# A change to a kernel

A Trainium2 kernel in Tile. Each change is traced through the code before it is run; then its result is given, and at the end why.

## The inputs

From the reference program:

~~~python
D_MODEL = 1024
BATCH = 1
SEQ = 1024
DEPTH = 1
DEC_BATCH = 8
DEC_SEQ = 4
PAST_LEN = 2048
PAGE_SIZE = 128
N_HEADS = 8
N_KV_HEADS = 2
HEAD_DIM = 64
GQA_GROUP = N_HEADS // N_KV_HEADS
ATTN_WIDTH = N_HEADS * HEAD_DIM
KV_WIDTH = N_KV_HEADS * HEAD_DIM
WINDOW = 128
CHUNK = 128
N_GATE_GROUPS = 4
GMLP_WIDTH = D_MODEL - ATTN_WIDTH
GROUP_CH = GMLP_WIDTH // N_GATE_GROUPS
PROJ_WIDTH = ATTN_WIDTH + 2 * KV_WIDTH + 2 * GMLP_WIDTH
D_FF = 2816
RMS_EPS = 1e-6
FFN_RESIDUAL = 0.5
kernel_name = "hymba_gmlp_swa_sink_macaron_step"
_first_inputs = setup_inputs
_narrow_inputs = setup_inputs
~~~

The reference program's inputs, by name, type and shape:

~~~text
x_prompt: float32 [1, 1024, 1024]
x_sample: float32 [8, 4, 1024]
cache_k: float32 [1, 8, 128, 2, 64]
cache_v: float32 [1, 8, 128, 2, 64]
ffn1_norm: float32 [1, 1024]
ffn1_w_gate: float32 [1, 1024, 2816]
ffn1_w_up: float32 [1, 1024, 2816]
ffn1_w_down: float32 [1, 2816, 1024]
mix_norm: float32 [1, 1024]
w_in: float32 [1, 1024, 1792]
attn_sinks: float32 [1, 8]
gmlp_v_norm: float32 [1, 4, 128]
gmlp_w_spatial: float32 [1, 4, 128, 128]
gmlp_b_spatial: float32 [1, 4, 128]
attn_out_norm: float32 [1, 512]
gmlp_out_norm: float32 [1, 512]
w_out: float32 [1, 1024, 1024]
ffn2_norm: float32 [1, 1024]
ffn2_w_gate: float32 [1, 1024, 2816]
ffn2_w_up: float32 [1, 1024, 2816]
ffn2_w_down: float32 [1, 2816, 1024]
final_norm: float32 [1024]
~~~

## The kernel

This version passes the check below. Parts that the changes do not touch are left out, as marked.

~~~python
from collections import deque
from contextlib import ExitStack
import numpy as np
import concourse.bass as bass
import concourse.tile as tile
from concourse import bacc, mybir
from concourse.bass_utils import run_bass_kernel_spmd
from concourse.masks import make_identity
F32 = mybir.dt.float32
F32R = mybir.dt.float32r
BF16 = mybir.dt.bfloat16
I32 = mybir.dt.int32
AF = mybir.ActivationFunctionType
ALU = mybir.AluOpType
AX = mybir.AxisListType
PSUM = bass.MemoryType.PSUM
D = 1024
NF = 22
NP = 11
NT = 1056
H = 528
PC = 264
T = [H, H]
T0 = [0, H]
HPIECES = [[(h, 0, PC), (h, PC, PC)] for h in range(2)]
DOUBLES = [list(range(p, min(p + 2, NP))) for p in range(0, NP, 2)]
NEG = 1.0e30
RATE = [0.5, 0.67, 0.7, 0.5]
ON_POOL = {0: (), 1: (), 2: (1, 4, 6)}
STEPS = [(1, 5, 0, 2), (1, 0, 1, 1), (1, 1, 1, 1)]
LAT = {"rstd": 9.0, "gate": 14.7, "qk": 12.5, "pt": 5.0, "gelu": 7.2, "squares": 7.6, "sample": 12, "burst": 6.5, "keys": 9.6, "norm": 6.5, "factors": 10}
GELU_A = 0.044715 ** 0.5
GELU_C = 0.7978845608028654
def build(nc, tc, ctx, A):
    dbl = ctx.enter_context(tc.tile_pool(name="dbl", bufs=30))
    gp = ctx.enter_context(tc.tile_pool(name="g", bufs=4))
    wp = ctx.enter_context(tc.tile_pool(name="w", bufs=8))
    cp = ctx.enter_context(tc.tile_pool(name="c", bufs=1))
    tp = ctx.enter_context(tc.tile_pool(name="tmp", bufs=9))
    sp = ctx.enter_context(tc.tile_pool(name="small", bufs=4))
    dram = ctx.enter_context(tc.tile_pool(name="dram", bufs=1, space=bass.MemoryType.DRAM))
    psum = ctx.enter_context(ExitStack())
    def psum_pool(banks):
        nonlocal ps
        psum.close()
        ps = psum.enter_context(tc.tile_pool(name=f"ps{banks}", bufs=8 // banks, space=PSUM, reuse_waits="tile"))
    ps = None
    psum_pool(1)
    V, S, G, PE = nc.vector, nc.scalar, nc.gpsimd, nc.tensor
    load = nc.sync.dma_start
    def dtile(nm, shape=(128, 2, H), dt=F32):
        return dbl.tile(list(shape), dt, tag="d", name=nm)
    def gtile(nm, shape=(128, 2, H)):
        return gp.tile(list(shape), F32, tag="g", name=nm)
    def tmp(nm, dt=F32):
        return tp.tile([128, H], dt, tag="tmp", name=nm)
    def pst(nm):
        return ps.tile([128, 512], F32, tag="ps", name=nm)
    def pst2(nm):
        t = ps.tile([128, 2, 512], F32, tag="ps", name=nm)
        return t[:, :, :PC]
    def halves(x):
        return x.rearrange("p (j n) -> p j n", j=2)
    def small(nm, n=4, p=128):
        return sp.tile([p, n], F32, tag=f"s_{nm}", name=nm, bufs=1 if nm[0] == "s" else 2 if nm[0] == "g" else 3)
    class Quad:
        def __init__(self, nm, n, dt=F32, t=None):
            self.t = t or [dtile(f"{nm}{i}", dt=dt) for i in range(n // 2)]
        def __call__(self, k, o, n):
            return self.t[k // 2][:, k % 2, o:o + n]
    ones = cp.tile([128, 128], F32, name="ones")
    V.memset(ones, 1.0)
    ident = cp.tile([128, 128], F32, name="ident")
    make_identity(nc, ident[:])
    gains = cp.tile([128, 44], F32, name="gains")
    rst = cp.tile([128, NT], F32, name="rst")
    def raw_load(src, n=1024):
        raw = wp.tile([128, 1024], F32, tag="raw", name="raw", bufs=6)
        load(raw[:, :n], src)
        return raw
    def wtile(nm, shape=(128, 2, 512)):
        return wp.tile(list(shape), F32R, tag="w", name=nm)
    def wload(src, lo_on=None):
        raw = raw_load(src)
        hi, lo = wtile("whi", (128, 1024)), wtile("wlo", (128, 1024))
        S.copy(hi, raw)
        (lo_on or V).tensor_sub(lo, raw, hi.bitcast(F32))
        return hi, lo
    def wsplit(src):
        w = wtile("wb")
        S.copy(w[:, 0], src)
        V.tensor_sub(w[:, 1], src, w[:, 0].bitcast(F32))
        return w
    def mm3(p, n, w, xh, xl, ks, o, wcol=lambda k: k * 128):
        last = 3 * len(ks) - 1
        for i, k in enumerate(ks):
            for j, (a, b) in enumerate(((0, xh), (0, xl), (1, xh))):
                c = wcol(k)
                PE.matmul(p[:, :n], lhsT=w[a][:, c:c + 128], rhs=b(k, o, n), start=(3 * i + j == 0), stop=(3 * i + j == last))
    def tiny_rsqrt(a, n):
        b, c = small("gr", 5)[:, :n], small("gt", 5)[:, :n]
        V.tensor_scalar(c.bitcast(I32), a.bitcast(I32), 1, None, op0=ALU.arith_shift_right)
# ... lines 103 to 109 left out
        V.scalar_tensor_tensor(a, c, 5.0, b, op0=ALU.add, op1=ALU.mult)
    def busy(n):
        pw = pst("warm")
        for _ in range(n):
            PE.matmul(pw[:, :128], lhsT=ones, rhs=ones, start=True, stop=True)
    def rstd(acc, o, n, mul, eps, put, last=None):
        full, rest = n // 128, n % 128
        nj = full + (rest > 0)
        p = pst("pn")
        terms = [acc] if last is None else [acc, last]
        for t, a in enumerate(terms):
            for j in range(nj):
                m = min(128, n - j * 128)
                PE.matmul(p[:m, j:j + 1], lhsT=a[:, o + j * 128:o + j * 128 + m], rhs=ones[:, 0:1], start=(t == 0 and (j == 0 or last is None)),
                          stop=(t == len(terms) - 1), skip_group_check=last is not None)
            if last is not None:
                busy(7 if t else 4)
        v = small("gv", 5)
        if rest:
            V.memset(v, 1.0)
            V.tensor_scalar(v[:rest, full:nj], p[:rest, full:nj], mul, eps, op0=ALU.mult, op1=ALU.add)
        V.tensor_scalar(v[:, :full], p[:, :full], mul, eps, op0=ALU.mult, op1=ALU.add)
        tiny_rsqrt(v[:, :nj], nj)
        yield 0.3, LAT["rstd"]
        p = pst("pr")
        for j in range(nj):
            m = min(128, n - j * 128)
            if j == 4:
                put(p, o)
                p = pst("pr2")
            PE.matmul(p[:, j % 4 * 128:j % 4 * 128 + m], lhsT=v[:m, j:j + 1].to_broadcast([m, 128]), rhs=ident[:m, :m], start=True, stop=True)
        put(p[:, :n] if nj <= 4 else p[:, :rest], o if nj <= 4 else o + 512)
        yield 1.0, 1
    def squares(acc, x, o, n, first, add=None, on=None):
        s = acc[:, o:o + n] if first else tmp("sq")[:, :n]
        if on is None:
            S.activation(s, x, AF.Square)
        else:
            on.tensor_mul(s, x, x)
        if not first:
            (add or G).tensor_add(acc[:, o:o + n], acc[:, o:o + n], s)
    class Prep:
        def __init__(self, X, g0, plan):
            self.X, self.g0, self.plan = X, g0, plan
            self.hi, self.lo, self.acc = [None] * 2, [None] * 2, [None] * 2
            self.units, self.wait, self.gen, self.known = [0, 0], [[], []], [None] * 2, [False] * 2
        def split(self, h, k):
            n = T[h]
            if self.hi[h] is None:
                self.hi[h] = Quad(f"xh{h}", 8, F32R)
                self.lo[h] = Quad(f"xl{h}", 8, F32R)
            x, hi = self.X[h](k, 0, n), self.hi[h](k, 0, n)
            g = gains[:, self.g0 + k:self.g0 + k + 1]
            i = S.activation(hi, x, AF.Copy, scale=g)
            V.scalar_tensor_tensor(self.lo[h](k, 0, n), x, g, hi.bitcast(F32), op0=ALU.mult, op1=ALU.subtract)
            return i
        def square(self, h, k, add=None, on=None):
            first = self.acc[h] is None
            if first:
                self.acc[h] = tmp("acc")
            squares(self.acc[h], self.X[h](k, 0, T[h]), 0, T[h], first, add, on)
        def chunk(self, h, k):
            self.split(h, k)
            self.square(h, k)
        def evac(self, h, fn):
            self.units[h] += 1
            self.wait[h].append(fn)
            for hh in self.plan.get(sum(self.units), ()):
                self.step(hh)
            for hh in range(2):
                if self.known[hh]:
                    for f in self.wait[hh]:
                        f()
                    self.wait[hh] = []
        def step(self, h):
            if self.gen[h] is None:
                self.gen[h] = self.factors(h)
            next(self.gen[h])
        def factors(self, h):
            def put(p, o):
                t = T0[h] + o
                S.copy(rst[:, t:t + p.shape[-1]], p)
            g = rstd(self.acc[h], 0, T[h], 1.0 / D, 1e-6, put)
            yield next(g)
            y = next(g)
            self.known[h] = True
            yield y
    def rs(h, o, n):
        return rst[:, T0[h] + o:T0[h] + o + n]
    class Blocks:
        def __init__(self, src, parts=None):
            self.w, self.src, self.s = {}, src, None
            if parts is None:
                self.r1, self.r2 = raw_load(src[:, :1024]), raw_load(src[:, 1024:])
            else:
                self.r1, self.r2 = (wp.tile([128, 1024], F32, tag="raw", name="raw", bufs=6) for _ in range(2))
                self.load(*parts)
        def load(self, *parts):
            for q in parts:
                load((self.r1, self.r2)[q // 2][:, q % 2 * 512:q % 2 * 512 + 512], self.src[:, q * 512:(q + 1) * 512])
        def plain(self, *which):
            for k in which:
                self.w[k] = wsplit(self.blocks()[k])
            return self.w
        def sums(self):
            b = self.blocks()
            for dst, x in (("22", "21"), ("21", "11"), ("11", "22"), ("12", "11")):
                V.tensor_add(b[dst], b[dst], b[x])
            return {"s1": b["22"], "s3": b["21"], "s2": b["11"], "s4": b["12"]}
        def __getitem__(self, nm):
            if nm not in self.w:
                if nm[0] == "s" and self.s is None:
                    self.s = self.sums()
                self.w[nm] = wsplit(self.s[nm] if nm[0] == "s" else self.blocks()[{"a": "11"}.get(nm, nm)])
            return self.w[nm]
        def blocks(self):
            return {"22": self.r1[:, :512], "11": self.r1[:, 512:], "21": self.r2[:, :512], "12": self.r2[:, 512:]}
    def operands(X, g0):
        b = {(i, j): [X[j].t[2 * i + kk] for kk in range(2)] for i in range(2) for j in range(2)}
        out = {}
        def norm(i, j):
            for kk in range(2):
                for c in range(2):
                    x, k = b[i, j][kk][:, c], 4 * i + 2 * kk + c
                    V.scalar_tensor_tensor(x, x, gains[:, g0 + k:g0 + k + 1], rs(j, 0, H), op0=ALU.mult, op1=ALU.mult)
        def split(nm, src):
            out[nm] = []
            for kk in range(2):
                hi, lo = dtile("th", dt=F32R), dtile("tl", dt=F32R)
                S.copy(hi, src[kk])
                V.tensor_sub(lo, src[kk], hi.bitcast(F32))
                out[nm].append((hi, lo))
        def each(f):
            for kk in range(2):
                f(kk)
        b11, b12, b21, b22 = b[0, 0], b[0, 1], b[1, 0], b[1, 1]
        def build(nm):
            if nm == "a":
                norm(0, 0)
            elif nm == "s1":
                norm(0, 1)
                each(lambda kk: V.tensor_sub(b11[kk], b11[kk], b12[kk]))
            elif nm == "s2":
                norm(1, 1)
                each(lambda kk: V.scalar_tensor_tensor(b11[kk], b11[kk], -1.0, b22[kk], op0=ALU.mult, op1=ALU.subtract))
            elif nm == "s3":
                each(lambda kk: V.tensor_sub(b12[kk], b22[kk], b12[kk]))
            elif nm == "12":
                norm(1, 0)
            elif nm == "22":
                each(lambda kk: V.scalar_tensor_tensor(b21[kk], b11[kk], -1.0, b21[kk], op0=ALU.mult, op1=ALU.subtract))
            split(nm, {"a": b11, "s1": b11, "s2": b11, "s3": b12, "s4": b22, "12": b21, "22": b21}[nm])
        return out, build
    ORDER = ["a", "s2", "s3", "s1", "s4", "22", "12"]
    SUMS = [3, 4, 6, 7, 8, 10, 12, 14, 15, 16, 18]
    PLAIN = {"22": 0, "a": 512, "12": 1536}
    def ffn(X, P, wgu, wd, residual, first, done, tail):
        ht = {nm: dram.tile([128, NP, H], F32, name=f"ht_{nm}") for nm in ORDER}
        ws = {nm: dram.tile([128, NP, 512], F32, name=f"ws_{nm}") for nm in ("s1", "s2", "s3", "s4")}
        def put_away(p, ga, gb):
            b11, b12, b21, b22 = ga[:, 1], ga[:, 0], gb[:, 1], gb[:, 0]
            m1, m2, t4 = tmp("m1"), tmp("m2"), tmp("t4")
            V.tensor_sub(m1, b11, b12)
            V.tensor_add(m2, b22, m1)
            V.tensor_sub(t4, m2, b21)
            V.tensor_sub(b12, b22, b12)
            for nm, x in (("a", b11), ("s4", b22), ("12", b21), ("s1", m1), ("s2", m2), ("22", t4), ("s3", b12)):
                load(ht[nm][:, p, :], x)
        plan = deque((nm, q) for nm in ORDER for q in DOUBLES)
        loaded, have = deque(), deque()
        rest = deque((h, i) for j in (0, 2) for h in (1, 0) for i in (j, j + 1))
        def fetch(n):
            for nm, q in [plan.popleft() for _ in range(min(n, len(plan)))]:
                n, p0 = len(q), q[0]
                raw, t = wp.tile([128, 1024], F32, tag="raw", name="raw", bufs=6), dtile("ht")
                src = ws[nm][:, p0:p0 + n, :] if nm in ws else wd[p0:p0 + n, :, PLAIN[nm]:PLAIN[nm] + 512].rearrange("p k n -> k p n")
                tc.keep_in_program_order(load(t[:, :n], ht[nm][:, p0:p0 + n, :]))
                tc.keep_in_program_order(load(raw[:, :n * 512].rearrange("p (a n) -> p a n", a=n), src))
                loaded.append((n, raw, t))
        def split(n):
            for n, raw, t in [loaded.popleft() for _ in range(min(n, len(loaded)))]:
                th, tl = dtile("hh", dt=F32R), dtile("hl", dt=F32R)
                if tail and not plan and len(loaded) < 2:
                    wh, wl = (gp.tile([128, 1024], F32R, tag="g", name=x) for x in ("whg", "wlg"))
                else:
                    wh, wl = wtile("whi", (128, 1024)), wtile("wlo", (128, 1024))
                S.copy(wh[:, :n * 512], raw[:, :n * 512])
                V.tensor_sub(wl[:, :n * 512], raw[:, :n * 512], wh[:, :n * 512].bitcast(F32))
                S.copy(th[:, :n], t[:, :n])
                V.tensor_sub(tl[:, :n], t[:, :n], th[:, :n].bitcast(F32))
                have.append([((wh, th, i), (wh, tl, i), (wl, th, i)) for i in range(n)])
        def reload():
            if rest:
                h, i = rest.popleft()
                if type(X[h]) is Quad:
                    X[h] = [None] * 4
                X[h][i] = dtile(f"x{h}{i}")
                tc.keep_in_program_order(load(X[h][i], residual(i, h)))
        def sum_down(p):
            for nm, x in Blocks(wd[p]).sums().items():
                load(ws[nm][:, p, :], x)
        ga, gb = gtile("ga"), gtile("gb")
        raws = [dtile(f"raw_up{i}") for i in range(2)]
        def products(stage, w, h):
            tiles = [(row, j, pst("pg")) for row in range(2) for j in range(2)]
            for k in range(8):
                for half in P.plan.get((stage, k), ()):
                    P.step(half)
                for row, j, p in tiles:
                    wk, c = w[f"{row + 1}{k // 4 + 1}"], k % 4 * 128
                    for i, (a, b) in enumerate(((0, P.hi), (0, P.lo), (1, P.hi))):
                        PE.matmul(p[:, :PC], lhsT=wk[:, a, c:c + 128], rhs=b[h](k, j * PC, PC), start=(k == 0 and i == 0), stop=(k == 7 and i == 2))
            for row, j, p in tiles:
                S.copy(((ga, gb) if stage % 2 == 0 else raws)[row][:, h, j * PC:(j + 1) * PC], p[:, :PC])
        for h in range(2):
            for i in range(2):
                products(2 * h + i, first[i], h)
        psum_pool(2)
        def finish_pair0():
            r = rst.rearrange("p (h n) -> p h n", h=2)
            for g, u in zip((ga, gb), raws):
                V.tensor_mul(g, g, r)
                S.activation(g, g, AF.Silu)
                V.tensor_mul(g, g, r)
                V.tensor_mul(g, g, u)
            return ga, gb
        B, build = operands(X, P.g0)
        units = [(p, m) for p in range(1, NP) for m in range(2)]
        W, st = {}, {}
        def prepare(n):
            if n < len(units):
                W[n] = Blocks(wgu[units[n]])
                for nm in ("a", "12", "22", "s2", "s1", "s3", "s4"):
                    W[n][nm]
        def mm(ps_, n, nm, start):
            w, b = W[n][nm], B[nm]
            for j in range(2):
                for kk in range(4):
                    for i, (a, c) in enumerate(((0, 0), (0, 1), (1, 0))):
                        PE.matmul(ps_[:, j], lhsT=w[:, a, kk * 128:(kk + 1) * 128], rhs=b[kk // 2][c][:, kk % 2, j * PC:(j + 1) * PC],
                                  start=(start and kk == 0 and i == 0), stop=(kk == 3 and i == 2), skip_group_check=True)
        def keep(nm, p):
            t = tmp(nm)
            S.copy(halves(t), p)
            return t
        def begin(n):
            if n < len(units):
                st[n] = pst2("pa")
                mm(st[n], n, "a", True)
        G_ = {1: (gtile("ga"), gtile("gb"))}
        def first_two():
            ga, gb = G_[1]
            for n in range(2):
                W[n] = Blocks(wgu[units[n]])
            a, c, b, t = [None] * 2, [None] * 2, [None] * 2, {}
            def both(nm, ps_, start):
                build(nm)
                for n in range(2):
                    if start:
                        ps_[n] = pst2("pa")
                    mm(ps_[n], n, nm, start)
            def save(nm, dst):
                S.copy(halves(dst), a[0])
                t[nm] = keep(nm, a[1])
            def result(ps_, dst, nm, neg=False):
                V.tensor_add(halves(dst), ps_[0], halves(dst))
                S.activation(dst, dst, AF.Silu, scale=-1.0 if neg else 1.0)
                x = tmp("x")
                V.tensor_add(halves(x), ps_[1], halves(t[nm]))
                if neg:
                    V.scalar_tensor_tensor(dst, x, -1.0, dst, op0=ALU.mult, op1=ALU.mult)
                else:
                    V.tensor_mul(dst, x, dst)
            both("a", a, True)
            save("s", ga[:, 0])
            both("12", b, True)
            result(b, ga[:, 0], "s")
            build("s1")
            for n in range(2):
                W[n]["22"]
            both("s2", a, False)
            save("u", ga[:, 1])
            for n in range(2):
                c[n] = pst2("pc")
                mm(c[n], n, "s1", True)
            both("s3", a, False)
            save("v", gb[:, 1])
            result(c, gb[:, 1], "v", True)
            both("s4", c, False)
            result(c, ga[:, 1], "u")
            pair0 = finish_pair0()
            prepare(2)
            build("22")
            begin(2)
            for n in range(2):
                mm(a[n], n, "22", False)
            S.activation(halves(gb[:, 0]), a[0], AF.Silu, scale=-1.0)
            V.scalar_tensor_tensor(halves(gb[:, 0]), a[1], -1.0, halves(gb[:, 0]), op0=ALU.mult, op1=ALU.mult)
            put_away(0, *pair0)
            put_away(1, *G_.pop(1))
        first_two()
        for n, (p, m) in list(enumerate(units))[2:]:
            a = st.pop(n)
            if m == 0:
                G_[p] = gtile("ga"), gtile("gb")
            ga, gb = G_[p]
            def read(nm, dst):
                if m:
                    return keep(nm, a)
                S.copy(halves(dst), a)
                return dst
            def out(dst, c, t, neg):
                if m == 0:
                    V.tensor_add(halves(dst), c, halves(t))
                    return
                x = tmp("x")
                V.tensor_add(halves(x), c, halves(t))
                if neg:
                    V.scalar_tensor_tensor(dst, x, -1.0, dst, op0=ALU.mult, op1=ALU.mult)
                else:
                    V.tensor_mul(dst, x, dst)
            s = read("s", ga[:, 0])
            b = pst2("pb")
            mm(b, n, "12", True)
            out(ga[:, 0], b, s, False)
            mm(a, n, "s2", False)
            u = read("u", ga[:, 1])
            c = pst2("pc")
            mm(c, n, "s1", True)
            mm(a, n, "s3", False)
            v = read("v", gb[:, 1])
            prepare(n + 1)
            if n == len(units) - 1:
                fetch(2)
            if n in SUMS:
                sum_down(SUMS.index(n))
            out(gb[:, 1], c, v, True)
            begin(n + 1)
            if n == len(units) - 1:
                split(2)
            mm(a, n, "22", False)
            if m == 0:
                S.activation(halves(gb[:, 0]), a, AF.Silu, scale=-1.0)
                S.activation(gb[:, 1], gb[:, 1], AF.Silu, scale=-1.0)
            else:
                V.scalar_tensor_tensor(halves(gb[:, 0]), a, -1.0, halves(gb[:, 0]), op0=ALU.mult, op1=ALU.mult)
            mm(c, n, "s4", False)
            out(ga[:, 1], c, u, False)
            if m == 0:
                S.activation(ga, ga, AF.Silu)
            else:
                if n == len(units) - 1:
                    fetch(2)
                    reload()
                    reload()
                put_away(p, *G_.pop(p))
            W.pop(n)
        U = [gtile(f"u{i}") for i in range(2)]
        def evacuate(nm, d, p, j0, nj):
            def x(row, h):
                c = 4 * row + d
                return (X[h].t if type(X[h]) is Quad else X[h])[c // 2][:, c % 2, j0 * PC:(j0 + nj) * PC].rearrange("p (j n) -> p j n", j=nj)
            def add(row, col, src, by):
                moved[0] = V.scalar_tensor_tensor(x(row, 2 - col), src, by, x(row, 2 - col), op0=ALU.mult, op1=ALU.add)
                if (nm, row, col) in (("s1", 1, 2), ("s4", 0, 2), ("22", 1, 1), ("12", 0, 1)):
                    done(2 - col, j0, nj, 4 * row + d)
            p = p[:, :nj]
            u = halves(U[d // 2][:, d % 2])
            if nm == "a":
                S.copy(u, p)
                add(0, 1, p, 0.5)
            elif nm == "s2":
                V.tensor_sub(u, u, p)
                add(0, 2, u, 0.5)
            elif nm == "s3":
                V.tensor_add(u, u, p)
                add(1, 1, u, -0.5)
                add(1, 2, u, -0.5)
            elif nm == "s1":
                add(1, 2, p, -0.5)
                add(0, 2, p, 0.5)
            else:
                add(*{"s4": (0, 2, p, 0.5), "22": (1, 1, p, -0.5), "12": (0, 1, p, 0.5)}[nm])
        moved = [None]
        for nm in ORDER:
# ... lines 495 to 498 left out
            for bi, size in enumerate(sizes):
# ... lines 500 to 507 left out
                if bi == 0:
                    ps_ = [None] * 4
                end = bi == len(sizes) - 1
                if late and end:
                    tail()
                for j0, nj in ((0, 1), (1, 1)) if late and end else ((0, 2),):
                    for d in range(4):
                        if ps_[d] is None:
                            ps_[d] = pst2("pd")
                        for j in range(j0, j0 + nj):
                            for oi, o in enumerate(ops):
                                for i, (w, t, k) in enumerate(o):
                                    PE.matmul(ps_[d][:, j], lhsT=w[:, k * 512 + d * 128:k * 512 + (d + 1) * 128], rhs=t[:, k, j * PC:(j + 1) * PC],
                                              start=(bi == 0 and oi == 0 and i == 0), stop=(end and oi == len(ops) - 1 and i == 2))
                        if end:
                            evacuate(nm, d, ps_[d][:, j0:j0 + nj], j0, nj)
    def plain_weights(wgu):
        return [Blocks(wgu[0, i]).plain("11", "21", "12", "22") for i in range(2)]
    def pair(x, i, t, n):
        return x[2 * i:2 * i + 2, :, t:t + n].rearrange("k p n -> p k n")
    X = [Quad(f"x{h}", 8) for h in range(2)]
    P1 = Prep(X, 0, {(1, 3): [0], (2, 2): [1], (2, 3): [0], (2, 7): [1]})
    def load_x(h, *ks):
        for k in ks:
            load(X[h](k, 0, H), A["x"][k, :, T0[h]:T0[h] + H])
    load(gains, A["gains"])
    load_x(0, 0)
    gb_ = Blocks(A["f1_gu"][0, 0], (1, 2))
    busy(12)
    P1.split(0, 0)
    load_x(0, 1, 2, 3)
    gb_.load(0, 3)
    gb_.plain("11", "21")
    for k in range(1, 4):
        P1.split(0, k)
    load_x(0, 4, 5, 6, 7)
    first = [gb_.plain("12", "22")]
# ... lines 545 to 569 left out
    class Interleave:
        def __init__(self):
            self.pending, self.active, self.now, self.credit, self.width = deque(), [], 0.0, 0.0, 2
        def later(self, gen, wait=None):
            if wait is not None:
                self.active.append((self.now + wait, False, gen))
            else:
                self.pending.append(gen)
        def step(self, must=False):
            started = sum(a[1] for a in self.active)
            if self.pending and started < self.width:
                self.active.append((self.now, True, self.pending.popleft()))
            ready = [a for a in self.active if a[0] <= self.now] or (must and sorted(self.active, key=lambda a: a[0])[:1])
            if not ready:
                return False
            a = ready[0]
            self.active.remove(a)
            got = next(a[2], None)
            if got:
                self.now += got[0]
                self.credit -= got[0]
                self.active.append((self.now + got[1], a[1], a[2]))
            return True
        def __call__(self, cost, rate):
            self.now += cost
            self.credit = min(self.credit + rate * cost, LAT["burst"])
            while self.credit > 0 and self.step():
                pass
        def until(self, done):
            while not done() and (self.pending or self.active):
                self.step(must=True)
    I = Interleave()
    finished, have_v = {}, set()
    def count(h, which, of):
        finished[h, which] = finished.get((h, which), 0) + 1
        if finished[h, which] == of:
            finished[h, which] = True
            I.later(norm_out(h, which), wait=LAT["norm"])
    QT, UT, GNS = [None] * 2, [None] * 2, [None] * 2
    def gelu2(y, p, r, n):
        s = tmp("gs")
        V.tensor_mul(y, p, r)
        S.activation(s[:, :n], y, AF.Square, scale=GELU_A)
        V.scalar_tensor_tensor(s[:, :n], s[:, :n], 1.0, y, op0=ALU.add, op1=ALU.mult)
        S.activation(s[:, :n], s[:, :n], AF.Tanh, scale=GELU_C)
        V.scalar_tensor_tensor(y, s[:, :n], 1.0, y, op0=ALU.add, op1=ALU.mult)
    def proj(P, h, kind, i, w, rate):
# ... lines 617 to 638 left out
        if kind == "k":
            I.later(new_keys(h), wait=LAT["keys"])
        if kind == "v":
            I.later(values(h, y), wait=LAT["keys"])
        if kind == "g":
            I.later(spatial(h, i, y), wait=LAT["gelu"])
    def new_keys(h):
        p = pst("pt")
# ... lines 647 to 655 left out
    def token_major(y):
        p, p2 = pst("pt"), pst("pt2")
        for j in range(4):
            PE.transpose(p[:, j * 128:(j + 1) * 128], y[:, j * 128:(j + 1) * 128], ident)
        PE.transpose(p2[:16, :128], y[:, 512:528], ident)
        return p, p2
    def values(h, y):
        p, p2 = token_major(y)
        S.copy(VT[:, 4 * h:4 * h + 4, :], p.rearrange("p (j c) -> p j c", j=4))
        S.copy(VS[:, h, :], p2[:16, :128])
        if h == 1:
            load(A["pv"], VT[:, 7, :])
        load(A["svn"][16 * h:16 * h + 16], VS[:, h, :])
        have_v.add(h)
        yield 0.5, 0
# ... lines 671 to 685 left out
        for i, (src, j, m, dst) in enumerate(rows):
# ... lines 687 to 707 left out
    def attention(b):
# ... lines 709 to 713 left out
        Pt = [wp.tile([128, 4, 256], F32, tag="raw", name="P", bufs=6) for c in range(2)]
        mx, nm, sm = small("mx", 8), small("nm", 8), small("den", 8)
# ... lines 716 to 741 left out
        PT = [gtile("PT", (128, 2, 512)) for c in range(2)]
# ... lines 743 to 757 left out
    def sample_attention(h):
# ... lines 759 to 777 left out
        V.tensor_reduce(mc, Sx, axis=AX.X, op=ALU.max)
        V.tensor_scalar(mc, mc, sinks_s, -1.0, op0=ALU.max, op1=ALU.mult)
        S.activation(Sx, Sx, AF.Exp, bias=mc, accum_out=sm)
        S.activation(es, mc, AF.Exp, bias=sinks_s)
        V.tensor_add(es, es, sm)
        V.reciprocal(es, es)
        V.tensor_scalar_mul(Sx, Sx, es)
        cv = tmp("cv")[:, :512].rearrange("p (b k) -> p b k", b=4)
        load(cv, A["cvK"][:, 4 * h:4 * h + 4, :])
        yield 1.5, LAT["sample"]
        p1 = pst("sp1")
        PE.transpose(p1[:, :128], Sx[:, :128], ident)
        PE.transpose(p1[:16, 128:256], Sx[:, 128:144], ident)
        t1 = tmp("spt")
        S.copy(t1[:, :128], p1[:, :128])
        S.copy(t1[:16, 128:256], p1[:16, 128:256])
        yield 0.2, 3
        po = pst("spo")
        PE.matmul(po[:, :128], lhsT=VS[:, h, :], rhs=t1[:16, 128:256], start=True, stop=False)
        for b in range(4):
            c = slice(b * 32, (b + 1) * 32)
            PE.matmul(po[:, c], lhsT=cv[:, b, :], rhs=t1[:, c], start=False, stop=(b == 3))
        pv = po[:, :128].rearrange("p (b c g t) -> p c g b t", b=4, c=2, g=4)
        for c in range(2):
# ... lines 802 to 804 left out
        count(h, 0, 5)
        yield 0.8, 2
    OH, OL, factors = [None] * 2, [None] * 2, {}
    def raw_out(h, which):
        return (QT[h], 16) if which == 0 else (UT[h], 20)
    def norm_out(h, which):
        src, _ = raw_out(h, which)
        n = T[h]
        acc, r = tmp("oacc"), tmp("orst")
        for k in range(4):
            squares(acc, src(k, 0, n), 0, n, k == 0, V)
        yield 0.0, LAT["squares"]
        yield from rstd(acc, 0, n, 1.0 / 512, 1e-6, lambda p, o: S.copy(r[:, o:o + p.shape[-1]], p))
        factors[h, which] = r
    def split_out(h, which):
        I.until(lambda: (h, which) in factors)
        src, g0 = raw_out(h, which)
        n, r = T[h], factors[h, which]
        if OH[h] is None:
            OH[h], OL[h] = [None] * 4, [None] * 4
        for k in range(4):
            c = 4 * which + k
            if c % 2 == 0:
                OH[h][c // 2], OL[h][c // 2] = dtile("oh", dt=F32R), dtile("ol", dt=F32R)
            x, hi, lo = src(k, 0, n), OH[h][c // 2][:, c % 2], OL[h][c // 2][:, c % 2]
            V.scalar_tensor_tensor(x, x, gains[:, g0 + k:g0 + k + 1], r, op0=ALU.mult, op1=ALU.mult)
            S.copy(hi, x)
            V.tensor_sub(lo, x, hi.bitcast(F32))
    def out_proj(h, ds, ws, rate):
        hi, lo = Quad("oh", 8, t=OH[h]), Quad("ol", 8, t=OL[h])
        banks = {}
        for which in (1, 0):
            for d, w in zip(ds, ws):
                for hh, o, n in HPIECES[h]:
                    if which:
                        banks[d, o] = pst("pw")
                    p = banks[d, o]
                    for i, k in enumerate(range(4 * which, 4 * which + 4)):
                        for j, (a, b) in enumerate(((0, hi), (0, lo), (1, hi))):
                            PE.matmul(p[:, :n], lhsT=w[a][:, k * 128:(k + 1) * 128], rhs=b(k, o, n), start=(which == 1 and i == j == 0), stop=(which == 0 and i == 3 and j == 2))
                    if not which:
                        x = X[h](d, o, n)
                        V.tensor_add(x, x, p[:, :n])
                    I(n * 12 / 2400, rate)
                if not which:
                    final(h, d)
    Pm, P2 = Prep(X, 8, {2: [0], 4: [0], 8: [1], 12: [1]}), Prep(X, 24, {(1, 7): [1], (2, 3): [1]})
    def to_mixer(h, j0, nj, d):
        if h == 0:
            Pm.chunk(h, d)
        else:
            Pm.split(h, d)
    ffn(X, P1, A["f1_gu"], A["f1_d"], lambda i, h: pair(A["x"], i, T0[h], H), first, to_mixer, None)
    alibi = wp.tile([128, 8, 256], BF16, tag="w", name="alibi")
    psum_pool(1)
    sinks = cp.tile([128, 8], F32, name="sinks")
    gate_c = wp.tile([128, 2, 4, 128], F32, tag="w", name="gate_c")
    bsp, wt = gate_c[:, 0], gate_c[:, 1]
    bss = cp.tile([128, 4, 16], F32, name="bss")
    wts = cp.tile([16, 4, 16], F32, name="wts")
    sinks_s = cp.tile([128, 1], F32, name="sinks_s")
    KT = dtile("KT", (128, NT))
    VT = dtile("VT", (128, 8, 128))
    VS = cp.tile([16, 2, 128], F32, name="VS")
    kinds = [("k", 0), ("v", 0)] + [(t, i) for t in "qug" for i in range(4)]
    jobs = [("p", h, kind, i) for h in range(2) for kind, i in kinds] + [("o", h, None, ds) for h in range(2) for ds in ((0, 1), (2,), (3,), (4,), (5,), (6,), (7,))]
    spill = dram.tile([8, 128, NT], F32, name="spill")
    def final(h, d):
        P2.square(h, d, V)
        load(spill[d, :, T0[h]:T0[h] + H], X[h](d, 0, H))
        if h:
            P2.split(1, d)
    def weights(t, h, kind, i):
        if t == "p":
            return [wload(A["w_in"][{"k": 0, "v": 1, "q": 2, "u": 6, "g": 10}[kind] + i], lo_on=G if i else None)]
        return [wload(A["w_out"][d]) for d in i]
    todo, have = deque(jobs), deque()
    def ahead(n):
        while todo and sum(len(x) for x in have) < n:
            have.append(weights(*todo.popleft()))
    ahead(2)
    for k in range(8):
        Pm.square(1, k)
    for job in jobs:
        ahead(3)
        w = have.popleft()
        t, h, kind, i = job
        if job == jobs[2]:
            mixer_consts()
        if t == "p":
            proj(Pm, h, kind, i, w[0], RATE[h])
            if (kind, i) == ("q", 3):
                I.later(sample_attention(h))
                for b in range(4 * h, 4 * h + 4):
                    I.later(attention(b))
            if (h, kind, i) == (1, "g", 2):
                split_out(0, 1)
        else:
            if i == (0, 1):
                split_out(h, 0)
                if h:
                    I.later(P2.factors(0), wait=LAT["factors"])
            out_proj(h, i, w, RATE[2 + h])
            if h == 0 and i == (5,):
                split_out(1, 1)
            if h:
                for d in i:
                    P2.split(0, d)
    I.until(lambda: P2.known[0])
    first = plain_weights(A["f2_gu"])
    load(A["skc"], A["ck"][:, 4:128, :])
    load(A["svc"], A["cv"][:, 4:128, :])
    fin, ends, pieces = {}, [], [(0, 0, 2), (1, 0, 1), (1, 1, 1)]
    def last(h, j0, nj, d):
        if (h, d, j0, nj) in STEPS:
            next(ends[0])
        for piece, (hh, j, m) in enumerate(pieces):
            if hh == h and j0 <= j < j0 + nj:
                one(piece, h, j * PC, m * PC, d)
    def tail():
        next(ends[0])
        ends.pop()
    def one(piece, h, o, n, d):
        first = piece not in fin
        if first:
            fin[piece] = tmp("facc")
# ... lines 931 to 938 left out
        def put(p, o2):
            m = p.shape[-1]
            r = tmp("fr")
            S.copy(r[:, :m], p)
            for k in range(8):
                x, g = X[h](k, o + o2, m), gains[:, 32 + k:33 + k]
                if k in ON_POOL[piece]:
                    S.activation(x, x, AF.Copy, scale=g)
                    G.tensor_mul(x, x, r[:, :m])
                else:
                    V.scalar_tensor_tensor(x, x, g, p if piece == 2 else r[:, :m], op0=ALU.mult, op1=ALU.mult)
                if k % 2:
                    load(pair(A["y"], k // 2, T0[h] + o + o2, m), X[h].t[k // 2][:, :, o + o2:o + o2 + m])
        if piece == 2:
            ends.pop()
        ends.append(rstd(fin[piece], 0, n, 1.0 / D, 1e-6, put, end))
    ffn(X, P2, A["f2_gu"], A["f2_d"], lambda i, h: pair(spill, i, T0[h], H), first, last, tail)
    for _ in ends[0]:
        pass
def _heads():
    return np.concatenate([np.arange(64) + 64 * (4 * c + g) for g in range(4) for c in range(2)])
def _ktile(w):
    n = w.shape[1] // 128
    return w.reshape(8, 128, n, 128).transpose(2, 1, 0, 3).reshape(n, 128, 1024)
def _blocks(w):
    b = w.reshape(2, 4, 128, 2, NP, 128).transpose(4, 3, 0, 2, 1, 5).reshape(NP, 2, 2, 128, 512)
    return np.concatenate([b[:, 1, 1], b[:, 0, 0], b[:, 1, 0], b[:, 0, 1]], axis=2)
def _down(w):
    b = w.reshape(2, NP, 128, 2, 512).transpose(1, 3, 0, 2, 4)
    return np.concatenate([b[:, 1, 1], b[:, 0, 0], b[:, 1, 0], b[:, 0, 1]], axis=2)
def _tokens():
    return np.concatenate([np.arange(512), 1024 + np.arange(16), 512 + np.arange(512), 1040 + np.arange(16)])
def _cols(*vs):
    return np.concatenate([v.reshape(-1, 128).T for v in vs], axis=1)
def layout(i):
# ... lines 974 to 987 left out
    a["sinks"] = np.tile(i["attn_sinks"][0][None], (128, 1))
    a["sinks_s"] = np.tile(np.repeat(i["attn_sinks"][0], 4), 4)[:, None]
    a["vn"] = np.tile(i["gmlp_v_norm"][0][None], (16, 1, 1))
    a["bsp"] = np.tile(i["gmlp_b_spatial"][0][None], (128, 1, 1))
    a["bss"] = np.tile(i["gmlp_b_spatial"][0][None, :, :4], (128, 1, 4))
    wt = i["gmlp_w_spatial"][0].transpose(2, 0, 1)
    a["wt"] = wt
    a["wts"] = np.tile(wt[:4, :, :4], (4, 1, 4))
# ... lines 996 to 1002 left out
    row = np.arange(128)
# ... lines 1004 to 1010 left out
OUTS = {"y": (8, 128, NT), "pk": (128, 128), "pv": (128, 128), "skc": (8, 124, 128), "svc": (8, 124, 128),
        "skn": (32, 128), "svn": (32, 128), "scv": (32, 4, 128)}
def program(shapes):
    nc = bacc.Bacc("TRN2", target_bir_lowering=False, num_devices=1, dynamic_dma_scratch_size=1024)
    aps = {k: nc.dram_tensor(k, s, F32, kind="ExternalInput").ap() for k, s in shapes.items()}
    aps.update({k: nc.dram_tensor(k, s, F32, kind="ExternalOutput").ap() for k, s in OUTS.items()})
    with tile.TileContext(nc) as tc, ExitStack() as ctx:
        build(nc, tc, ctx, aps)
    return nc
def kernel(**inputs):
    arrays = layout(inputs)
    nc = program({k: v.shape for k, v in arrays.items()})
    r = run_bass_kernel_spmd(nc, [arrays], core_ids=[0]).results[0]
    y = np.empty((NT, D), np.float32)
    y[_tokens()] = r["y"].reshape(D, NT).T
    kv = [np.concatenate([r[f"s{c}c"], r[f"s{c}n"].reshape(8, 4, 128)], axis=1).reshape(1, 8, 128, 2, 64) for c in "kv"]
    return (y[:1024].reshape(1, 1024, D), y[1024:].reshape(8, 4, D),
            r["pk"].reshape(1, 1, 128, 2, 64), r["pv"].reshape(1, 1, 128, 2, 64),
            kv[0], kv[1], r["scv"].reshape(1, 8, 4, 512))
~~~

## The check

Each version is built for the chip and then run in the instruction-level simulator with its race detector on. The run must end, and the outputs must be finite and agree with the reference within bounds. A version can fail by a data race, a semaphore race, a deadlock, NaN or inf, wrong values, a read of memory that it has not written, or a refusal by the build. The simulator fills memory that was never written with NaN and refuses most reads of bytes that still belong to an earlier tile. Tile gives a tile its slot at its first write; tiles of one tag take their slots in the order in which the code first writes them, while other ready work may be reordered; a deadlock over slots is found when the kernel is built.

## Change 1, to the kernel above

~~~diff
--- before.py
+++ after.py
@@ -28,7 +28,7 @@
 RATE = [0.5, 0.67, 0.7, 0.5]
 ON_POOL = {0: (), 1: (), 2: (1, 4, 6)}
 STEPS = [(1, 5, 0, 2), (1, 0, 1, 1), (1, 1, 1, 1)]
-LAT = {"rstd": 9.0, "gate": 14.7, "qk": 12.5, "pt": 5.0, "gelu": 7.2, "squares": 7.6, "sample": 12, "burst": 6.5, "keys": 9.6, "norm": 6.5, "factors": 10}
+LAT = {"rstd": 9.0, "gate": 14.7, "qk": 12.5, "pt": 5.0, "gelu": 9.0, "squares": 7.6, "sample": 12, "burst": 6.5, "keys": 9.6, "norm": 6.5, "factors": 10}
 GELU_A = 0.044715 ** 0.5
 GELU_C = 0.7978845608028654
 def build(nc, tc, ctx, A):
@@ -261,9 +261,14 @@
             split(nm, {"a": b11, "s1": b11, "s2": b11, "s3": b12, "s4": b22, "12": b21, "22": b21}[nm])
         return out, build
     ORDER = ["a", "s2", "s3", "s1", "s4", "22", "12"]
-    SUMS = [3, 4, 6, 7, 8, 10, 12, 14, 15, 16, 18]
+    SUMS = ([3, 4, 6, 7, 8, 10, 12, 14, 15, 16, 18], [7, 8, 9, 10, 11, 12, 14, 15, 16, 18, 20])
+    EARLY = [2, 3, 4, 5]
     PLAIN = {"22": 0, "a": 512, "12": 1536}
-    def ffn(X, P, wgu, wd, residual, first, done, tail):
+    def early_weights(wgu, n):
+        raw = wp.tile([128, 1024], F32, tag="raw", name="raw", bufs=6)
+        load(raw.rearrange("p (a n) -> p a n", a=2), wgu[n // 2, n % 2].rearrange("k (a b n) -> k a b n", a=2, b=2)[:, :, 1, :])
+        return {"a": wsplit(raw[:, :512]), "12": wsplit(raw[:, 512:])}
+    def ffn(X, P, wgu, wd, residual, first, done, tail, ops=None):
         ht = {nm: dram.tile([128, NP, H], F32, name=f"ht_{nm}") for nm in ORDER}
         ws = {nm: dram.tile([128, NP, 512], F32, name=f"ws_{nm}") for nm in ("s1", "s2", "s3", "s4")}
         def put_away(p, ga, gb):
@@ -308,9 +313,7 @@
         def sum_down(p):
             for nm, x in Blocks(wd[p]).sums().items():
                 load(ws[nm][:, p, :], x)
-        ga, gb = gtile("ga"), gtile("gb")
-        raws = [dtile(f"raw_up{i}") for i in range(2)]
-        def products(stage, w, h):
+        def products(stage, w, h, dst):
             tiles = [(row, j, pst("pg")) for row in range(2) for j in range(2)]
             for k in range(8):
                 for half in P.plan.get((stage, k), ()):
@@ -320,12 +323,15 @@
                     for i, (a, b) in enumerate(((0, P.hi), (0, P.lo), (1, P.hi))):
                         PE.matmul(p[:, :PC], lhsT=wk[:, a, c:c + 128], rhs=b[h](k, j * PC, PC), start=(k == 0 and i == 0), stop=(k == 7 and i == 2))
             for row, j, p in tiles:
-                S.copy(((ga, gb) if stage % 2 == 0 else raws)[row][:, h, j * PC:(j + 1) * PC], p[:, :PC])
-        for h in range(2):
-            for i in range(2):
-                products(2 * h + i, first[i], h)
+                S.copy(dst[row][:, h, j * PC:(j + 1) * PC], p[:, :PC])
+        if ops is None:
+            plain = (gtile("ga"), gtile("gb")), [dtile(f"raw_up{i}") for i in range(2)]
+            for h in range(2):
+                for i in range(2):
+                    products(2 * h + i, first[i], h, plain[i])
         psum_pool(2)
         def finish_pair0():
+            (ga, gb), raws = plain
             r = rst.rearrange("p (h n) -> p h n", h=2)
             for g, u in zip((ga, gb), raws):
                 V.tensor_mul(g, g, r)
@@ -333,13 +339,14 @@
                 V.tensor_mul(g, g, r)
                 V.tensor_mul(g, g, u)
             return ga, gb
-        B, build = operands(X, P.g0)
-        units = [(p, m) for p in range(1, NP) for m in range(2)]
-        W, st = {}, {}
+        B, build = ops or operands(X, P.g0)
+        units = [(p, m) for p in range(0 if ops else 1, NP) for m in range(2)]
+        sums = SUMS[1 if ops else 0]
+        W, st, A11 = {}, {}, {}
         def prepare(n):
             if n < len(units):
                 W[n] = Blocks(wgu[units[n]])
-                for nm in ("a", "12", "22", "s2", "s1", "s3", "s4"):
+                for nm in ("22", "s2", "s1", "s3", "s4") if n in A11 else ("a", "12", "22", "s2", "s1", "s3", "s4"):
                     W[n][nm]
         def mm(ps_, n, nm, start):
             w, b = W[n][nm], B[nm]
@@ -355,15 +362,44 @@
         def begin(n):
             if n < len(units):
                 st[n] = pst2("pa")
-                mm(st[n], n, "a", True)
-        G_ = {1: (gtile("ga"), gtile("gb"))}
+                mm(st[n], n, "s2" if n in A11 else "a", True)
+        G_ = {}
+        def early():
+            for i, n in enumerate(EARLY):
+                p, m = units[n]
+                W[n] = first[i] if i < len(first) else early_weights(wgu, n)
+                if m == 0:
+                    G_[p] = (gtile("ga"), None)
+                dst = G_[p][0][:, 0]
+                a = pst2("pa")
+                mm(a, n, "a", True)
+                A11[n] = tmp("a11") if m else G_[p][0][:, 1]
+                S.copy(halves(A11[n]), a)
+                if i < 2:
+                    P.step(1)
+                b = pst2("pb")
+                mm(b, n, "12", True)
+                if m == 0:
+                    V.tensor_add(halves(dst), b, halves(A11[n]))
+                    S.activation(dst, dst, AF.Silu)
+                else:
+                    x = tmp("x")
+                    V.tensor_add(halves(x), b, halves(A11[n]))
+                    V.tensor_mul(dst, x, dst)
+                W.pop(n)
+                if i in (1, 2):
+                    build("s1" if i == 1 else "s2")
+        if ops:
+            early()
+        G_[units[0][0]] = gtile("ga"), gtile("gb")
         def first_two():
-            ga, gb = G_[1]
+            ga, gb = G_[units[0][0]]
             for n in range(2):
                 W[n] = Blocks(wgu[units[n]])
             a, c, b, t = [None] * 2, [None] * 2, [None] * 2, {}
             def both(nm, ps_, start):
-                build(nm)
+                if nm not in B:
+                    build(nm)
                 for n in range(2):
                     if start:
                         ps_[n] = pst2("pa")
@@ -384,7 +420,8 @@
             save("s", ga[:, 0])
             both("12", b, True)
             result(b, ga[:, 0], "s")
-            build("s1")
+            if "s1" not in B:
+                build("s1")
             for n in range(2):
                 W[n]["22"]
             both("s2", a, False)
@@ -397,7 +434,7 @@
             result(c, gb[:, 1], "v", True)
             both("s4", c, False)
             result(c, ga[:, 1], "u")
-            pair0 = finish_pair0()
+            pair0 = None if ops else finish_pair0()
             prepare(2)
             build("22")
             begin(2)
@@ -405,15 +442,20 @@
                 mm(a[n], n, "22", False)
             S.activation(halves(gb[:, 0]), a[0], AF.Silu, scale=-1.0)
             V.scalar_tensor_tensor(halves(gb[:, 0]), a[1], -1.0, halves(gb[:, 0]), op0=ALU.mult, op1=ALU.mult)
-            put_away(0, *pair0)
-            put_away(1, *G_.pop(1))
+            if pair0:
+                put_away(0, *pair0)
+            put_away(units[0][0], *G_.pop(units[0][0]))
         first_two()
         for n, (p, m) in list(enumerate(units))[2:]:
             a = st.pop(n)
             if m == 0:
-                G_[p] = gtile("ga"), gtile("gb")
+                G_[p] = G_[p][0] if n in A11 else gtile("ga"), gtile("gb")
             ga, gb = G_[p]
             def read(nm, dst):
+                if n in A11:
+                    dst = tmp(nm) if m or nm == "u" else dst
+                    V.tensor_add(halves(dst), a, halves(A11[n]))
+                    return dst
                 if m:
                     return keep(nm, a)
                 S.copy(halves(dst), a)
@@ -428,11 +470,12 @@
                     V.scalar_tensor_tensor(dst, x, -1.0, dst, op0=ALU.mult, op1=ALU.mult)
                 else:
                     V.tensor_mul(dst, x, dst)
-            s = read("s", ga[:, 0])
-            b = pst2("pb")
-            mm(b, n, "12", True)
-            out(ga[:, 0], b, s, False)
-            mm(a, n, "s2", False)
+            if n not in A11:
+                s = read("s", ga[:, 0])
+                b = pst2("pb")
+                mm(b, n, "12", True)
+                out(ga[:, 0], b, s, False)
+                mm(a, n, "s2", False)
             u = read("u", ga[:, 1])
             c = pst2("pc")
             mm(c, n, "s1", True)
@@ -441,22 +484,26 @@
             prepare(n + 1)
             if n == len(units) - 1:
                 fetch(2)
-            if n in SUMS:
-                sum_down(SUMS.index(n))
+            if n in sums:
+                sum_down(sums.index(n))
             out(gb[:, 1], c, v, True)
             begin(n + 1)
             if n == len(units) - 1:
                 split(2)
             mm(a, n, "22", False)
+            v = a
+            if n in A11:
+                v = halves(read("v2", gb[:, 0]))
             if m == 0:
-                S.activation(halves(gb[:, 0]), a, AF.Silu, scale=-1.0)
+                S.activation(halves(gb[:, 0]), v, AF.Silu, scale=-1.0)
                 S.activation(gb[:, 1], gb[:, 1], AF.Silu, scale=-1.0)
             else:
-                V.scalar_tensor_tensor(halves(gb[:, 0]), a, -1.0, halves(gb[:, 0]), op0=ALU.mult, op1=ALU.mult)
+                V.scalar_tensor_tensor(halves(gb[:, 0]), v, -1.0, halves(gb[:, 0]), op0=ALU.mult, op1=ALU.mult)
             mm(c, n, "s4", False)
             out(ga[:, 1], c, u, False)
             if m == 0:
-                S.activation(ga, ga, AF.Silu)
+                y = ga[:, 1] if n in A11 else ga
+                S.activation(y, y, AF.Silu)
             else:
                 if n == len(units) - 1:
                     fetch(2)
@@ -521,8 +568,6 @@
                                               start=(bi == 0 and oi == 0 and i == 0), stop=(end and oi == len(ops) - 1 and i == 2))
                         if end:
                             evacuate(nm, d, ps_[d][:, j0:j0 + nj], j0, nj)
-    def plain_weights(wgu):
-        return [Blocks(wgu[0, i]).plain("11", "21", "12", "22") for i in range(2)]
     def pair(x, i, t, n):
         return x[2 * i:2 * i + 2, :, t:t + n].rearrange("k p n -> p k n")
     X = [Quad(f"x{h}", 8) for h in range(2)]
@@ -791,7 +836,7 @@
         t1 = tmp("spt")
         S.copy(t1[:, :128], p1[:, :128])
         S.copy(t1[:16, 128:256], p1[:16, 128:256])
-        yield 0.2, 3
+        yield 0.2, 5
         po = pst("spo")
         PE.matmul(po[:, :128], lhsT=VS[:, h, :], rhs=t1[:16, 128:256], start=True, stop=False)
         for b in range(4):
@@ -830,10 +875,14 @@
             V.scalar_tensor_tensor(x, x, gains[:, g0 + k:g0 + k + 1], r, op0=ALU.mult, op1=ALU.mult)
             S.copy(hi, x)
             V.tensor_sub(lo, x, hi.bitcast(F32))
+    def parts_of(h):
+        return 0 if OH[h] is None else 2 * sum(x is not None for x in OH[h])
     def out_proj(h, ds, ws, rate):
-        hi, lo = Quad("oh", 8, t=OH[h]), Quad("ol", 8, t=OL[h])
+        hi, lo = (Quad("o", 8, t=x[h]) for x in (OH, OL))
         banks = {}
         for which in (1, 0):
+            if not which and parts_of(h) < 8:
+                split_out(h, 0)
             for d, w in zip(ds, ws):
                 for hh, o, n in HPIECES[h]:
                     if which:
@@ -848,7 +897,7 @@
                     I(n * 12 / 2400, rate)
                 if not which:
                     final(h, d)
-    Pm, P2 = Prep(X, 8, {2: [0], 4: [0], 8: [1], 12: [1]}), Prep(X, 24, {(1, 7): [1], (2, 3): [1]})
+    Pm, P2 = Prep(X, 8, {1: [0], 5: [0], 8: [1], 12: [1]}), Prep(X, 24, {})
     def to_mixer(h, j0, nj, d):
         if h == 0:
             Pm.chunk(h, d)
@@ -872,8 +921,6 @@
     def final(h, d):
         P2.square(h, d, V)
         load(spill[d, :, T0[h]:T0[h] + H], X[h](d, 0, H))
-        if h:
-            P2.split(1, d)
     def weights(t, h, kind, i):
         if t == "p":
             return [wload(A["w_in"][{"k": 0, "v": 1, "q": 2, "u": 6, "g": 10}[kind] + i], lo_on=G if i else None)]
@@ -883,6 +930,7 @@
         while todo and sum(len(x) for x in have) < n:
             have.append(weights(*todo.popleft()))
     ahead(2)
+    first, ops = [], operands(X, P2.g0)
     for k in range(8):
         Pm.square(1, k)
     for job in jobs:
@@ -901,17 +949,18 @@
                 split_out(0, 1)
         else:
             if i == (0, 1):
-                split_out(h, 0)
-                if h:
+                if h == 0:
+                    split_out(h, 0)
+                else:
                     I.later(P2.factors(0), wait=LAT["factors"])
             out_proj(h, i, w, RATE[2 + h])
             if h == 0 and i == (5,):
                 split_out(1, 1)
-            if h:
-                for d in i:
-                    P2.split(0, d)
-    I.until(lambda: P2.known[0])
-    first = plain_weights(A["f2_gu"])
+            if h and i in ((3,), (4,)):
+                I.until(lambda: P2.known[0])
+                ops[1]("a" if i == (3,) else "12")
+            if h and i in ((6,), (7,)):
+                first.append(early_weights(A["f2_gu"], EARLY[len(first)]))
     load(A["skc"], A["ck"][:, 4:128, :])
     load(A["svc"], A["cv"][:, 4:128, :])
     fin, ends, pieces = {}, [], [(0, 0, 2), (1, 0, 1), (1, 1, 1)]
@@ -952,7 +1001,7 @@
         if piece == 2:
             ends.pop()
         ends.append(rstd(fin[piece], 0, n, 1.0 / D, 1e-6, put, end))
-    ffn(X, P2, A["f2_gu"], A["f2_d"], lambda i, h: pair(spill, i, T0[h], H), first, last, tail)
+    ffn(X, P2, A["f2_gu"], A["f2_d"], lambda i, h: pair(spill, i, T0[h], H), first, last, tail, ops)
     for _ in ends[0]:
         pass
 def _heads():
~~~

### Trace

1. Hunks in order.
- `LAT["gelu"]` 7.2 to 9.0: start of `spatial`.
- `SUMS` becomes two lists, `EARLY = [2, 3, 4, 5]`, and new `early_weights` (tags "raw" and "w").
- `ffn` takes `ops`; `products` takes `dst`; the plain pair runs only without `ops`.
- `units` starts at p=0 with `ops`; `A11`; `prepare` and `begin` skip "a" and "12" for early units.
- New `early()`: PSUM tag "ps", tags "g" and "tmp", `P.step(1)`, `build("s1")`, `build("s2")`.
- `first_two` and the main loop are adapted to it.
- `plain_weights` is removed; the sample yield goes 3 to 5.
- `out_proj` calls `split_out(h, 0)` itself; `parts_of` is new.
- `Pm` plan `{1:[0],5:[0],...}`, `P2` plan empty; `P2.split` calls are removed.
- `operands` moves ahead of the jobs; "a" and "12" are built after (3,) and (4,); `first` is filled after (6,) and (7,).

2. Do names resolve? `ops` is also the name in `enumerate(ops)` in the down loop, so the parameter is rebound there. `B`, `units`, `sums`, `early`, `first_two` and `finish_pair0` all use it earlier. `plain` is unset with `ops`, but `pair0 = None if ops else finish_pair0()` skips its reader. In the first ffn `dst` is `plain[i]`, with i equal to the old `stage % 2`. The first pass is unchanged.

3. Does `operands(X, P2.g0)` see the right tiles? It reads `X[j].t`, while `reload` turns X[h] into a list. The next lines call `Pm.square(1, k)`, which calls `self.X[h](k, ...)`, so X[h] is a Quad again there. `out_proj` later adds in place (`V.tensor_add(x, x, p[:, :n])`), so the captured tiles receive the final values.

4. Is "a" built too soon? `norm(0, 0)` reads X[0] tiles 0 and 1, the h=0 half. All of h=0's `final` calls, with their squares and spill stores, precede h=1's jobs. `I.until(lambda: P2.known[0])` precedes the build, so `rs(0)` is written. "12" takes `norm(1, 0)`, also h=0. The second half's factors need `P2.acc[1]`, complete after (7,). `early` steps factor 1 at i=0 (statistics) and i=1 (`put`, `rst` for h=1). `build("s1")`, which reads `rs(1)`, is at the end of i=1; `build("s2")` follows i=2. The build order a, 12, s1, s2, s3, s4, 22 is the old one, so the in-place chain is kept. `if nm not in B` stops a second build.

5. Are the early weights the right blocks? `_blocks` concatenates 22, 11, 21, 12 in 512 columns each. `(a b n)` with a=2, b=2 and b index 1 takes 512:1024 (11) and 1536:2048 (12), landing in raw's two halves as "a" and "12". `wgu[n // 2, n % 2]` for n=2 is (1,0), which is units[2] when units starts at p=0; n=5 is (2,1). These agree.

6. Arithmetic for n=2 (m=0). Early: product "a" is copied to `ga[:, 1]`, and `dst = ga[:, 0]` becomes b + A11, then Silu. Main: `begin(2)` starts the bank with "s2". `u` goes to a tmp, s2 + A11. After "s3", `v = gb[:, 1]` is s2+s3+A11. After "22", v2 in `gb[:, 0]` gets the third sum and Silu with scale -1. Only then does `out(ga[:, 1], c, u, False)` overwrite A11. The last Silu covers `ga[:, 1]` only, since `ga[:, 0]` had its own. For n=3, A11 is a tmp, and `ga[:, 0]` was already multiplied in early. n=6 takes the old path. The values equal the old ones.

7. Accumulation flags: `begin` with "s2" passes start True at kk=0, i=0 for each j, one bank each, then "s3" and "22" add with start False. The Trainium skill's PSUM page says a matmul with first_mm clears the bits of its whole bank on the quadrants it writes; each j owns a bank, so no other group is cleared. V adds take one PSUM input each.

8. Slots of "g" (4): early holds ga for p=1 and p=2; `first_two` adds ga and gb for p=0, making 4. `put_away(0)` frees two before unit 2 writes its gb. At unit 4 the live ones are ga2 and gb2. Enough.

9. Slots of "tmp" (9): A11[3] and A11[5] are held. `first_two` adds s, u, v, x in turn, about 6 at most. Unit 3 holds the two A11 plus u, v, v2, x; after those, `put_away` takes 3. It fits.

10. Slots of "w" (8): after (7,), `first` holds 4; units 4 and 5 bring 2 each, after earlier pops. `prepare(2)` makes 5 beside two held "22" tiles, 7. `prepare(6)` makes 7 beside two of unit 5; the last waits for `mm(a, 5, "22")`, whose only PE predecessor of note is `begin(6)`, using already split "a". No cycle.

11. Slots of "d" (30): after early X 8 + 16 operands = 24; s3 makes 28 and frees b12's two; s4 reaches 30 and frees b22's two, leaving 28. For "22", b11 is last read before its split, giving 26 + 4 = 30. Without `raw_up` and P2's 16 there is less pressure than before.

12. PSUM in `out_proj(1, (0, 1))`: four banks stay open across `split_out(1, 0)`, whose `I.until` runs generator steps needing banks if `factors[1, 0]` is not yet set. Can they starve? Four slots of eight remain. `out_proj(0, (0, 1))` also held four while `I(...)` stepped an h=1 `spatial` generator, so such a step works with the remaining four. The open group's operands for `which == 1` are `OH[1][2:4]`, set by `split_out(1, 1)` at (5,). `Quad` keeps the list object itself, so entries 0 and 1 filled later are seen. `parts_of(1)` is 4, so the call happens once.

13. `Pm` plan: factor 0 becomes known at evac 5 instead of 4, so evacuations wait longer. `proj` is left out; eight banks and the old plan imply one evac per piece: five banks plus pr and pr2 make 7. `new_keys` is ready about 9.6 after k's end at 5.3, that is 14.9; evac 5 falls near 13.2, before it. The flush precedes the reader, but narrowly.

14. `psum_pool(2)` in the second ffn: the factor generator has finished. rstd's `pst` in the two-bank pool takes one slot each; a and b take two, pn or pr the rest, pr2 after `put(p, o)`. Sums: the list ends at n=20, before `fetch` at n=21, and holds 11 entries for NP=11.

15. Weighing: no fault was met. The riskiest new access is the held A11 in `ga[:, 1]`, closed by `tmp(nm) if m or nm == "u" else dst`; after it come the later `Pm` flush and the longer gelu wait, whose bodies are partly unseen. The forecast is a pass.

Verdict before the run: it passes the check (chance of passing: 80 in 100).

### Result

The version passed the check. It also gave the right result on a Trainium2 chip.

## Why change 1 passed

A near version deadlocked:

~~~text
DeadlockException: Deadlock detected!
Tile gv_19982 (needed by I-19983, InstMemset from kernel.py::129) is waiting for a slot of tag 's_gv' of pool 'small' (bufs=2); all of that tag's slots are held by gv_19480, gv_19816.
Tile tl_12903 (needed by I-12905, InstTensorTensor from kernel.py::240) is waiting for a slot of tag 'd' of pool 'dbl' (bufs=30); all of that tag's slots are held by a110_12275, a110_12276, a111_12277, a111_12278, th_11986, th_11990, th_12060, th_12064, th_12423, th_12427, th_12499, th_12503, th_12828, th_12832, th_12898, th_12902, tl_11987, tl_11991, tl_12061, tl_12065, tl_12424, tl_12428, tl_12500, tl_12504, tl_12829, tl_12833, tl_12899, x02_5695, x03_5709, x13_5633.
[cut]
~~~

From that version to this one:

~~~diff
--- before.py
+++ after.py
@@ -366,5 +366,4 @@
         G_ = {}
         def early():
-            slots = [dtile(f"a11{i}")[:, j] for i in range(len(EARLY) // 2) for j in range(2)]
             for i, n in enumerate(EARLY):
                 p, m = units[n]
@@ -375,5 +374,5 @@
                 a = pst2("pa")
                 mm(a, n, "a", True)
-                A11[n] = slots[i]
+                A11[n] = tmp("a11") if m else G_[p][0][:, 1]
                 S.copy(halves(A11[n]), a)
                 if i < 2:
@@ -455,5 +454,5 @@
             def read(nm, dst):
                 if n in A11:
-                    dst = tmp(nm) if m else dst
+                    dst = tmp(nm) if m or nm == "u" else dst
                     V.tensor_add(halves(dst), a, halves(A11[n]))
                     return dst
~~~

The place most likely to break is the "d" pool (30 slots) while `first_two` builds "s4". Counted as trace step 11 does, six operands of four tiles make 24; with b11, b21 and b22 (two each) the pool is exactly full at 30 in code order. The message shows fewer held, since b11 (x00, x01) and x12 are already released there. It holds because the partial products kept from `early` take no "d" slot: `A11[n] = tmp("a11") if m else G_[p][0][:, 1]`.

The near version wrote `dtile(f"a11{i}")[:, j]` inside a double comprehension. That makes a tile per `j`, so four, read last in units 2 to 5, after `first_two`. Its message lists two a110, two a111, 12 th, 11 tl and x02, x03, x13: 30. The waiting tl_12903 is the 24th operand tile. x13 is the half of b22 still being split, and x02, x03 wait for the "22" split behind it. Without the four a11 tiles the list is 26. The waiting `s_gv` tile is likely a consequence; the message is cut.

The companion line `dst = tmp(nm) if m or nm == "u" else dst` keeps the sum for `u` from overwriting A11 in `ga[:, 1]`, which later reads still need.

The deciding rule, slots held until a tile's last access, comes from the message and the code.

The trace in hindsight. Step 11 decided it: its sequence 24, 28, 26, 30, 28, 30 recounts correctly in code order and fits 30 slots. Steps 6, 8 and 9 cover where A11 moved: `ga[:, 1]` is not overwritten early, and the "g" and "tmp" counts stay within 4 and 9. In step 4 "h=1's jobs" holds for its "o" jobs only, because the "p" jobs of both halves come first in `jobs`. Step 13 rests on the left-out `proj` and on estimated times (14.9 against 13.2), and step 3 on left-out lines for X[h] becoming a Quad again. The pass settles both for this version, along with the bank doubt in step 12 and the "w" order in step 10. The chip result was also right.

To carry over. When partial results are kept across a phase that fills a tile pool, count the tiles actually created (one per call in a comprehension) at that pool's peak. If they move into a buffer already in use, check that nothing overwrites it before their last read.
